# A change to a kernel

A Trainium2 kernel in raw Bass. Each change is traced through the code before it is run; then its result is given, and at the end why.

## The inputs

From the reference program:

~~~python
D_MODEL = 1024
BATCH = 1
SEQ = 2048
DEPTH = 1
DEC_BATCH = 1
DEC_SEQ = 32
PAST_LEN = 1024
CHUNK = 64
D_MIX = D_MODEL
ML_HEADS = 4
ML_DIM = 128
ML_WIDTH = ML_HEADS * ML_DIM
SB_HEADS = 8
SB_DIM = 64
SB_WIDTH = SB_HEADS * SB_DIM
Q_BLOCK = 128
D_FF = 2816
CONV_W = 3
EPS = 1e-6
SPLIT_SIZES = (ML_WIDTH, ML_WIDTH, ML_WIDTH, ML_WIDTH, ML_HEADS, ML_HEADS, SB_WIDTH, SB_WIDTH, SB_WIDTH)
D_IN = 4 * ML_WIDTH + 2 * ML_HEADS + 3 * SB_WIDTH
kernel_name = "hymba_mlstm_stickbreaking_convffn_step"
_drawn_inputs = setup_inputs
def setup_inputs(seed: int = 0) -> dict:
    key = jax.random.key(seed)
    ks = jax.random.split(key, 32)
    nrm = lambda k, shape: jax.random.normal(k, shape, jnp.float32)
    return {
        "x_prompt": nrm(ks[0], (BATCH, SEQ, D_MODEL)),
        "x_sample": nrm(ks[1], (DEC_BATCH, DEC_SEQ, D_MODEL)),
        "c_prompt": nrm(ks[2], (BATCH, D_MODEL)),
        "c_sample": nrm(ks[3], (DEC_BATCH, D_MODEL)),
        "state_mlstm_c": 0.1 * nrm(ks[4], (DEPTH, DEC_BATCH, ML_HEADS, ML_DIM, ML_DIM)),
        "state_mlstm_n": 0.5 * nrm(ks[5], (DEPTH, DEC_BATCH, ML_HEADS, ML_DIM)),
        "state_mlstm_m": 0.5 * nrm(ks[6], (DEPTH, DEC_BATCH, ML_HEADS)),
        "cache_sb_k": nrm(ks[7], (DEPTH, DEC_BATCH, PAST_LEN, SB_HEADS, SB_DIM)),
        "cache_sb_v": nrm(ks[8], (DEPTH, DEC_BATCH, PAST_LEN, SB_HEADS, SB_DIM)),
        "state_ffn_conv": nrm(ks[9], (DEPTH, DEC_BATCH, CONV_W - 1, 2 * D_FF)),
        "w_ada": 0.5 * D_MODEL ** -0.5 * nrm(ks[10], (DEPTH, D_MODEL, 6 * D_MODEL)),
        "b_ada": 0.01 * nrm(ks[11], (DEPTH, 6 * D_MODEL)),
        "norm1_w": 1.0 + 0.02 * nrm(ks[12], (DEPTH, D_MODEL)),
        "w_in": D_MODEL ** -0.5 * nrm(ks[13], (DEPTH, D_MODEL, D_IN)),
        "b_ig": 0.1 * nrm(ks[14], (DEPTH, ML_HEADS)),
        "b_fg": 3.0 + 0.5 * nrm(ks[15], (DEPTH, ML_HEADS)),
        "ml_norm_w": 1.0 + 0.02 * nrm(ks[16], (DEPTH, ML_HEADS, ML_DIM)),
        "sb_q_norm_w": 1.0 + 0.02 * nrm(ks[17], (DEPTH, SB_DIM)),
        "sb_k_norm_w": 1.0 + 0.02 * nrm(ks[18], (DEPTH, SB_DIM)),
        "sb_out_norm_w": 1.0 + 0.02 * nrm(ks[19], (DEPTH, SB_WIDTH)),
        "w_out": D_MIX ** -0.5 * nrm(ks[20], (DEPTH, D_MIX, D_MODEL)),
        "norm2_w": 1.0 + 0.02 * nrm(ks[21], (DEPTH, D_MODEL)),
        "w_up": D_MODEL ** -0.5 * nrm(ks[22], (DEPTH, D_MODEL, 2 * D_FF)),
        "w_conv": CONV_W ** -0.5 * nrm(ks[23], (DEPTH, CONV_W, 2 * D_FF)),
        "b_conv": 0.01 * nrm(ks[24], (DEPTH, 2 * D_FF)),
        "w_down": D_FF ** -0.5 * nrm(ks[25], (DEPTH, D_FF, D_MODEL)),
    }
def setup_inputs(seed=0):
    import zlib
    import numpy as np
    out = dict(_drawn_inputs(seed))
    spreads = {}
    factors = {'cache_sb_k': 4.362,
     'b_fg': 2.693,
     'ml_norm_w': 8.0,
     'sb_q_norm_w': 8.0,
     'sb_k_norm_w': 2.823,
     'sb_out_norm_w': 8.0,
     'norm2_w': 2.784,
     'b_conv': 8.0}
    for name, (base, spread) in spreads.items():
        noise = np.random.default_rng([zlib.crc32(name.encode()), seed]).standard_normal(out[name].shape)
        drawn = base * np.exp(spread * noise) if base else spread * noise
        out[name] = __import__('jax').numpy.asarray(drawn.astype(out[name].dtype))
    for name, factor in factors.items():
        out[name] = (out[name] * factor).astype(out[name].dtype)
    return out
~~~

## The kernel

This version passes the check below. Parts that the changes do not touch are left out, as marked.

~~~python
from contextlib import ExitStack
import itertools
import numpy as np
import concourse.bass as bass
from concourse import mybir
F32 = mybir.dt.float32
F32R = mybir.dt.float32r
ACT = mybir.ActivationFunctionType
ALU = mybir.AluOpType
AX = mybir.AxisListType
P = 128
D = 1024
KD = D // P
SEQ, DEC, PAST = 2048, 32, 1024
NPT = SEQ // P
NT = NPT + 1
TOK = NT * P
MH, MD = 4, 128
SH, SD = 8, 64
W5 = 512
# ... lines 21 to 25 left out
NMOD = 2 * KD
# ... lines 27 to 33 left out
def at_least(eng, sem, value):
    if not (isinstance(value, int) and value <= 0):
        eng.wait_ge(sem, value)
def tok(t):
    return bass.ds(t * P, P)
class Kernel:
# ... lines 40 to 42 left out
    def sem(self, name):
        self.nsem += 1
        self.own.append(self.nc.alloc_semaphore(f"{name}_{self.nsem}"))
        return self.own[-1]
# ... lines 47 to 50 left out
    def sems(self, *names):
        return [self.sem(n) for n in names]
# ... lines 53 to 55 left out
def sbuf(nc, ctx, name, shape, dt=F32):
    return ctx.enter_context(nc.sbuf_tensor(name, shape, dt))
def psum(nc, ctx, name, shape):
    return ctx.enter_context(nc.psum_tensor(name, shape, F32))
# ... lines 60 to 66 left out
def turns_of_four(eng, body):
    for t in range(4):
        body(Turn(t, t, 0))
    with eng.Fori(1, NPT // 4 - 1) as q:
        for j in range(4):
# ... lines 72 to 78 stand in the diff
    for dst, which, flip in ((K[:, b], 1, 0), (Q[:, b, 0], 0, 0), (Q[:, b, 1], 0, 1)):
        for half in range(2):
            yield dst[half * SD:(half + 1) * SD], d["qk_T"][which, half ^ flip, h, :, 0:SEQ]
def front(k, c, gc, dec, Q, K):
# ... lines 83 to 88 left out
    NR, NW, NS, NB, NX = 2, 12, 3, 4, 3
    AHEAD = NW - KD
    BY_ACT = 4
    HN = MH * NT
    last = NT - 1
    spans = [(n * W5, W5) for n in range(SEQ // W5)] + [(SEQ, P)]
    thirds = ((0, 172), (172, 342), (342, W5))
    c_in = k.sem("c_loaded")
# ... lines 97 to 103 stand in the diff
    raw_in = [k.sem(f"w_raw_loaded{n}") for n in range(NR)]
    w_low_dve = k.sem("w_low_by_dve")
    w_high, w_low, w_used, summed, taken = k.sems("w_high", "w_low", "w_used", "projected", "psum_taken")
    stored = [k.sem(f"proj_stored{n}") for n in range(NS)]
# ... lines 108 to 110 left out
    turn_stored = [k.sem("turn_stored0"), k.sem("turn_stored1")]
    sample_copied, sample_joined = k.sems("sample_copied", "sample_joined")
    first_in = k.sem("first_head_loaded")
    wg_high, wg_low, gates_summed, gates_taken, pad_stored = k.sems(
        "wg_high", "wg_low", "gates_summed", "gates_taken", "pad_stored")
    gates_stored = [k.sem(f"gates_stored{n}") for n in range(3)]
# ... lines 117 to 123 left out
    with ExitStack() as s:
        with ExitStack() as early:
            h_plain = [sbuf(nc, early, f"h1_plain{n}", [P, KD, TOK]) for n in range(2)]
# ... lines 127 to 153 stand in the diff
        block = s.enter_context(nc.Block())
        ada = h_plain[1][:, :, 0:4 * W5]
        bias, rows = h_plain[0][0:2, 0, 0:4 * W5], h_plain[0][0:2, 1, 0:4 * W5]
        x = lambda t: xs[:, t % NX]
        junk = xs[:, NX]
        xT = lambda t: R[:, 2 * (t % 2):2 * (t % 2) + 2].rearrange("p b n -> p (b n)")
        which = lambda t: slice(int(t == NPT), int(t == NPT) + 1)
        h_raw = lambda t: h_plain[1][:, :, tok(t)]
# ... lines 162 to 165 left out
        grow = lambda n: turnbuf[0:HN, n // 4, n % 4 * P:(n % 4 + 1) * P].bitcast(F32)
        IG, FG, AB, LF, B, RUN, M, U, G, W0, W1, W2 = (grow(n) for n in range(12))
        init, cut_b = ends[:, 0], ends[:, 1]
        end_a, end_b, end_m, before = (row[0:1, 0:HN].rearrange("o (h n) -> o h n", n=NT) for row in (FG, AB, LF, W1))
# ... lines 170 to 173 left out
        def weight(q, part):
            slot = q % NW
            return ring[:, slot, part] if slot < KD else late[:, slot - KD, part]
# ... lines 177 to 184 left out
        def _(sp):
            def load_x(t):
                at_least(sp, x_turned, t - NX + 1)
                sp.dma_start(x(t), d["x_all"][tok(t), :]).then_inc(x_in[t % NX], 16)
            def load_w(q):
                g, kk = divmod(q, KD)
                if q >= NR:
                    low_ready(sp, q - NR)
                sp.dma_start(raw[:, q % NR], d["w_in7"][ORDER[g], kk * P:(kk + 1) * P, :]).then_inc(raw_in[q % NR], 16)
            def store(n):
# ... lines 195 to 199 left out
                sp.dma_start(d["proj_out"][ORDER[g], tok(t), :], stage[:, n % NS]).then_inc(stored[n % NS], 16)
            def load_first_head():
# ... lines 202 to 205 left out
                for q in range(NQ - NR, NQ):
                    low_ready(sp, q)
                for n, (dst, src) in enumerate(head_parts(d, Q, K, 0)):
# ... lines 209 to 222 stand in the diff
                store(t)
                if t == last - 2:
                    for q in range(KD + NR, NW):
                        load_w(q)
            for q in range(NW, 2 * KD):
                load_w(q)
            for g in range(1, NG):
                for t in range(NT):
                    if t % 2 == 0 and t // 2 < AHEAD + NR and g + 1 < NG:
                        load_w((g + 1) * KD + t // 2)
                    if t == last and g + 1 < NG:
                        for kk in range(AHEAD + NR, KD):
                            load_w((g + 1) * KD + kk)
# ... lines 236 to 242 left out
        def _(act):
            copy = lambda to, at: nc.scalar.activation(to, at, ACT.Copy)
            def spread(t):
                act.wait_ge(x_in[t % NX], 16 * (t // NX) + 16)
                at_least(act, x_scaled, t - NX + 1)
                nc.scalar.activation(junk, x(t), ACT.Square, accum_out=st[:, t % NX, 0:1]).then_inc(squared, 1)
                act.wait_ge(squared, t + 1)
                nc.scalar.activation(st[:, t % NX, 1:2], st[:, t % NX, 0:1], ACT.Sqrt, bias=c["eps"][:],
                                     scale=1.0 / D).then_inc(std1_ready, 1)
            def split(q):
                act.wait_ge(raw_in[q % NR], 16 * (q // NR) + 16)
# ... lines 254 to 261 left out
                copy(weight(q, 0), raw[:, q % NR]).then_inc(w_high, 1)
            def shift(t):
# ... lines 264 to 271 left out
                copy(hH[:, :, tok(t)], h_raw(t)).then_inc(h_high, 1)
            def take(n):
# ... lines 274 to 284 left out
                copy(stage[:, n % NS], acc[:, n % NB]).then_inc(sample_copied, 1)
# ... lines 286 to 292 left out
            def take_turned(m):
# ... lines 294 to 297 left out
                copy(qH(m), pT).then_inc(turn_taken, 1)
# ... lines 299 to 312 left out
            act.dma_start(bias, d["b_ada"][:, 0:4 * W5].to_broadcast([2, 4 * W5])).then_inc(small_in, 16)
            act.dma_start(n1[:], d["norm1_T"]).then_inc(small_in, 16)
            act.dma_start(c["norm2"][:], d["norm2_T"]).then_inc(small_in, 16)
            act.dma_start(wg[:], d["w_gate"].rearrange("(k p) n -> p k n", p=P)).then_inc(small_in, 16)
# ... lines 317 to 331 stand in the diff
                        split(q)
                take(t)
                if t + 2 < NT:
                    shift(t + 2)
                if t + 4 < NT:
                    spread(t + 4)
            for q in range(NW, 2 * KD):
                split(q)
            for g in range(1, NG):
                for t in range(NT):
# ... lines 342 to 345 left out
                    if t == last and g + 1 < NG:
# ... lines 347 to 358 left out
        def _(dve):
            v = nc.vector
            def scale_rows(t):
                dve.wait_ge(std1_ready, t + 1)
                v.reciprocal(st[:, t % NX, 2:3], st[:, t % NX, 1:2]).then_inc(rstd1_ready, 1)
                dve.wait_ge(rstd1_ready, t + 1)
                v.tensor_scalar(x(t), x(t), st[:, t % NX, 2:3], None, ALU.mult).then_inc(x_scaled, 1)
# ... lines 366 to 371 left out
            def gate_log():
# ... lines 373 to 381 left out
                v.scalar_tensor_tensor(out=LF, in0=FG, scalar=0.0, in1=AB, op0=ALU.min, op1=ALU.subtract).then_inc(lf_ready, 1)
# ... lines 383 to 385 left out
            def gate_ends():
                dve.wait_ge(ends_turned, 1)
                v.tensor_copy(flat(end_a), R[0:1, 0, 0:HN]).then_inc(ends_taken, 1)
                v.tensor_copy(flat(end_b), R[0:1, 0, P:P + HN]).then_inc(ends_taken, 1)
# ... lines 390 to 403 left out
            def gate_rows():
                dve.wait_ge(before_turned, 1)
                v.tensor_copy(gcol[:, 0:1], R[0:HN, 1, 0:1]).then_inc(before_taken, 1)
                dve.wait_ge(before_taken, 1)
                v.scalar_tensor_tensor(out=M, in0=B, scalar=gcol[:, 0:1], in1=RUN, op0=ALU.add, op1=ALU.max).then_inc(m_ready, 1)
                v.tensor_tensor(G, IG, B, ALU.subtract).then_inc(u_ready, 1)
                dve.wait_ge(m_ready, 1)
                v.tensor_tensor(U, B, M, ALU.subtract).then_inc(u_ready, 1)
                dve.wait_ge(u_ready, 2)
                v.tensor_copy(gcol[:, 1:2], U[:, P - 1:P]).then_inc(dl_ready, 1)
            def gate_columns():
                dve.wait_ge(w_ready, 3)
                v.tensor_scalar(dd[:], c["ident"][0:HN, 0:HN], W0[:, P - 1:P], -1.0, ALU.mult, ALU.mult).then_inc(diag_ready, 1)
                dve.wait_ge(w_turned, 1)
                for q in range(3):
                    src = R[:, 2, q * P:q * P + HN].rearrange("p (h n) -> p n h", h=MH)
                    v.tensor_copy(gc[:, :, q, :], src).then_inc(cols_taken, 1)
                dve.wait_ge(dec_summed, 1)
                v.tensor_copy(dec[:], R[:, 3, 0:HN].rearrange("p (h n) -> p n h", h=MH)).then_inc(cols_taken, 1)
            def turned_low(m):
                dve.wait_ge(turn_taken, m + 1)
                at_least(dve, low_stored, 16 * m)
                v.tensor_tensor(qL, pT, qH(m).bitcast(F32), ALU.subtract).then_inc(turn_low, 1)
            def split_lows(g):
                for q in range((g + 1) * KD, (g + 2) * KD):
                    if by_dve(q):
                        dve.wait_ge(w_high, q + 1)
                        v.tensor_tensor(weight(q, 1), raw[:, q % NR], weight(q, 0).bitcast(F32), ALU.subtract).then_inc(w_low_dve, 1)
            def join_sample(g):
# ... lines 433 to 437 left out
                v.tensor_tensor(at, at, acc[DEC:2 * DEC, n % NB], ALU.add).then_inc(taken if ORDER[g] != 4 else sample_joined, 1)
            def norm(m):
                n = FIRST + m
                if n % NT == last:
                    join_sample(n // NT)
                part = stage[:, n % NS]
                heads = part.rearrange("p (h e) -> p h e", e=SD)
                dve.wait_ge(taken, n + 1)
                v.tensor_tensor(sq[:, m % 2], part, part, ALU.mult).then_inc(squares, 1)
                dve.wait_ge(squares, m + 1)
                v.tensor_reduce(nst[:, m % 2, 0], sq[:, m % 2].rearrange("p (h e) -> p h e", e=SD), AX.X,
                                ALU.add).then_inc(reduced, 1)
                dve.wait_ge(std_ready, m + 1)
                v.reciprocal(nst[:, m % 2, 2], nst[:, m % 2, 1]).then_inc(rstd_ready, 1)
                dve.wait_ge(rstd_ready, m + 1)
                v.tensor_tensor(heads, heads, nst[:, m % 2, 2].unsqueeze(2).to_broadcast([P, SH, SD]),
                                ALU.mult).then_inc(scaled, 1)
                dve.wait_ge(scaled, m + 1)
                g = m // NT
# ... lines 457 to 467 stand in the diff
                for e, (a, b) in enumerate(thirds):
                    at = slice(n * W5 + a, n * W5 + b)
                    op = v.tensor_tensor(rows[:, at], acc[32 * e:32 * e + 2, n, a:b], bias[:, at], ALU.add)
                op.then_inc(rows_ready, 1)
            dve.wait_ge(mod_turned, 1)
            v.tensor_copy(c["mod"][:, 0:NMOD], acc[:, 0, 0:2 * NMOD].rearrange("p (j c) -> p j c", c=2)).then_inc(mod_ready, 1)
            dve.wait_ge(mod_ready, 1)
            v.tensor_scalar(c["A1"][:], c["mod"][:, KD:2 * KD, :], 1.0, None, ALU.add).then_inc(lead, 1)
            dve.wait_ge(lead, 1)
            v.tensor_tensor(c["A1"][:], c["A1"][:], n1[:].unsqueeze(2).to_broadcast([P, KD, 2]), ALU.mult).then_inc(scale1, 1)
# ... lines 478 to 483 stand in the diff
                if t + 3 < NT:
                    scale_rows(t + 3)
            join_sample(0)
            for n, (a, w) in enumerate(spans):
# ... lines 488 to 510 left out
        def _(pool):
            g_ = nc.gpsimd
            def split_low(q):
                pool.wait_ge(w_high, q + 1)
                g_.tensor_tensor(weight(q, 1), raw[:, q % NR], weight(q, 0).bitcast(F32), ALU.subtract).then_inc(w_low, 1)
            def low(t):
                pool.wait_ge(h_high, t + 1)
                to = hL[:, :, tok(t)] if t < NPT else hH[:, :, SEQ + DEC:SEQ + 2 * DEC]
                own = tok(t) if t < NPT else slice(SEQ, SEQ + DEC)
                g_.tensor_tensor(to, h_plain[1][:, :, own], hH[:, :, own].bitcast(F32), ALU.subtract).then_inc(h_low, 1)
# ... lines 521 to 580 left out
            for g in range(1, NG):
                for t in range(NT):
# ... lines 583 to 589 left out
                    if t == last and g + 1 < NG:
# ... lines 591 to 598 left out
        def _(pe):
            mm_, turn_ = nc.tensor.matmul, nc.tensor.transpose
# ... lines 601 to 604 left out
                for kk in range(KD):
                    op = turn_(xT(t)[:, kk * P:(kk + 1) * P], x(t)[:, kk * P:(kk + 1) * P], c["ident"][:])
                op.then_inc(x_turned, 1)
# ... lines 608 to 615 stand in the diff
                    op.then_inc(mod_summed, 1)
                pe.wait_ge(rows_ready, 4)
                for j in range(NMOD):
                    op = turn_(acc[:, 0, 2 * j:2 * j + 2], rows[:, j * P:(j + 1) * P], c["ident"][0:2, 0:2])
                op.then_inc(mod_turned, 1)
            def project(n):
# ... lines 622 to 637 stand in the diff
                pe.wait_ge(wg_low, 1)
                pe.wait_ge(dve_part, NT)
                pe.wait_ge(act_part, NT)
                for n, (a, w) in enumerate(spans):
                    at_least(pe, gates_taken, 2 * n - 6)
                    w = min(w, SEQ + DEC - a)
                    low, at = (hL, a) if a < SEQ else (hH, a + DEC)
                    for kk in range(KD):
                        at_k = kk // 4 * 64 + kk % 4 * 8
                        both = wgHL[:].rearrange("p a b n -> p (a b n)")[:, at_k:at_k + 40]
                        mm_(R[0:40, n % 4, 0:w], both, hH[:, kk, a:a + w], start=(kk == 0), stop=False,
                            skip_group_check=True)
                        op = mm_(R[0:8, n % 4, 0:w], both[:, 0:8], low[:, kk, at:at + w], start=False, stop=(kk == KD - 1),
                                 skip_group_check=True)
                    op.then_inc(gates_summed, 1)
            def turn_ends():
                pe.wait_ge(run_ready, 2)
                turn_(R[0:1, 0, 0:HN], RUN[:, P - 1:P], c["ident"][0:HN, 0:HN])
                turn_(R[0:1, 0, P:P + HN], B[:, P - 1:P], c["ident"][0:HN, 0:HN]).then_inc(ends_turned, 1)
            def turn_before():
                pe.wait_ge(before_ready, 2)
                turn_(R[0:HN, 1, 0:1], flat(before), c["ident"][0:1, 0:1]).then_inc(before_turned, 1)
            def turn_weights():
# ... lines 661 to 665 left out
                mm_(R[:, 3, 0:HN], c["nones"][0:HN, :], dd[:], start=True, stop=True).then_inc(dec_summed, 1)
# ... lines 667 to 694 left out
def attention(k, c, Q, K, rows0, LG0, RU0):
    nc, d = k.nc, k.d
    W4, NPB1 = 4, NPB + 1
    PROMPT, SAMPLE, KEYS, QUERIES = range(4)
# ... lines 699 to 731 left out
    before = lambda h: sum(items[n][0] == SAMPLE or items[n][1] < h for n in scored if items[n][0] != SAMPLE or h > 3)
    NZ, NX, RB, RS, RA, RC, RO = 3, 2, 4, 8, 8, 4, 4
    qk_in = [k.sem("qk_loaded0"), k.sem("qk_loaded1")]
    rest_in = k.sem("later_keys_loaded")
    v_in = [k.sem("v_loaded0"), k.sem("v_loaded1")]
# ... lines 737 to 741 left out
    taken = [k.sem("turned_taken_by_act"), k.sem("turned_taken_by_dve")]
    stored = [k.sem(f"o_stored{n}") for n in range(RO)]
    rows0_set, rows0_in = k.sems("first_rows_set", "first_rows_loaded")
    with ExitStack() as s:
        S = sbuf(nc, s, "aS", [P, RS, W5])
        C = sbuf(nc, s, "aC", [P, RC, SEQ + 1])
        A = sbuf(nc, s, "aA", [P, RA, W5])
        of = sbuf(nc, s, "aof", [P, RO, 2 * SD])
        OT = sbuf(nc, s, "aOT", [P, 2, 2 * P])
        xq = sbuf(nc, s, "bxq", [P, W5])
        xk = sbuf(nc, s, "bxk", [P, NPB1, W5])
# ... lines 753 to 758 stand in the diff
        sbuf(nc, s, "ak_place", [P, 2 * SEQ])
        halves = sbuf(nc, s, "ahalves", [P, SD])
        far_s = sbuf(nc, s, "bfar", [P, 4, DEC], F32R)
        ofs = sbuf(nc, s, "bof", [P, 2, 4 * SD])
        Z = psum(nc, s, "a_z", [P, NZ, W5])
        X = psum(nc, s, "a_x", [P, NX, W5])
# ... lines 765 to 776 left out
        def last(n):
# ... lines 778 to 791 left out
        def part(ring, depth, n):
# ... lines 793 to 805 left out
        def _(sp):
            def load(h):
                if h == 0:
                    load_values(h)
                    rest = slice(2 * W5, SEQ)
                    for dst, src in itertools.islice(head_parts(d, Q, K, 0), 2):
                        sp.dma_start(dst[:, rest].bitcast(F32), src[:, rest]).then_inc(rest_in, 16)
                else:
                    at_least(sp, z_ready, before(h - 1))
                    for dst, src in head_parts(d, Q, K, h):
                        sp.dma_start(dst.bitcast(F32), src).then_inc(qk_in[h % 2], 16)
# ... lines 817 to 822 left out
            def load_sample():
                own = tok(NPT)
                sp.dma_start(xq[:], d["proj_out"][5, own, :]).then_inc(past_k_in, 16)
                for x, g, cache, sem in ((xk, 6, "past_k", past_k_in), (vs, 3, "past_v", past_v_in)):
                    sp.dma_start(x[:, 0:NPB], d[cache].rearrange("(b p) n -> p b n", p=P)).then_inc(sem, 16)
                    sp.dma_start(x[:, NPB], d["proj_out"][g, own, :]).then_inc(sem, 16)
                sp.wait_ge(sample_set, 3)
                sp.wait_ge(rows0_set, 2)
                for n in range(3):
                    sp.dma_start(rows0[:, n].rearrange("p h e -> p (h e)"), d["proj_out"][n, tok(0), :]).then_inc(rows0_in, 16)
                sp.dma_start(LG0[0:1], d["ug_d"][0:1, :, tok(0)]).then_inc(rows0_in, 16)
                sp.dma_start(RU0[1:2], d["ug_d"][1:2, :, tok(0)]).then_inc(rows0_in, 16)
                sp.dma_start(d["o_d"][SEQ + DEC:, :], ofs[0:P - DEC].rearrange("p h n -> p (h n)")).then_inc(sample_stored, 16)
            def store(n):
                kind, h, i, g = items[n]
                sp.wait_ge(o_taken, both(n) + 1)
                if kind == PROMPT:
                    p = prompt_duo(n) % RO
                    for e, row_ in enumerate(duos[h][names[both(n)][2]]):
                        sp.dma_start(d["o_d"][tok(row_), h * SD:(h + 1) * SD], of[:, p, e * SD:(e + 1) * SD]).then_inc(stored[p], 16)
# ... lines 843 to 858 left out
            for n in range(RO):
                sp.wait_ge(stored[n], 16 * SH * NPT // RO)
# ... lines 861 to 880 left out
        def _(act):
            def passing(n, m):
                act.wait_ge(z_ready, m + 1)
                at_least(act, left_ready, m - RB + 1)
                nc.scalar.activation(part(B, RB, n), part(Z, NZ, n), ACT.Sigmoid, scale=-1.0).then_inc(pass_ready, 1)
            def stopping(n, m):
                if m >= RS:
                    act.wait_ge(turned, scored[m - RS] + 1)
                nc.scalar.activation(part(S, RS, n), part(Z, NZ, n), ACT.Sigmoid).then_inc(stop_ready, 1)
# ... lines 890 to 949 left out
        def _(pool):
# ... lines 951 to 955 left out
            nc.gpsimd.memset(LG0[:], 1.0).then_inc(rows0_set, 1)
            nc.gpsimd.memset(RU0[:], 1.0).then_inc(rows0_set, 1)
# ... lines 958 to 964 left out
        def _(pe):
# ... lines 966 to 991 left out
            def turn(n):
                kind, a, i, g = items[n]
                if kind in (KEYS, QUERIES):
                    pe.wait_ge(past_k_in, 48)
                    src, parts = (xk[:, a] if kind == KEYS else xq), 4
                else:
                    pe.wait_ge(w_ready, rank[n] + 1)
                    src, parts = part(S, RS, n), len(blocks(n))
# ... lines 1000 to 1004 left out
            def av(n, m):
# ... lines 1006 to 1014 left out
                weight = part(A, RA, n)
# ... lines 1016 to 1030 left out
            def turn_out(n, m):
# ... lines 1032 to 1038 left out
                for e, row_ in enumerate(duos[h][names[both(n)][2]]):
                    used = slice(0, SD if row_ == 0 else P)
                    mm = nc.tensor.matmul(O[:, both(n) % 2, 2 * P + e * SD:2 * P + (e + 1) * SD], OT[used, p % 2, e * P:(e + 1) * P],
                                          halves[used], start=True, stop=True, skip_group_check=True)
                mm.then_inc(out_turned, 1)
            for n in steps:
                every(turn, n - 3)
                scores(turn_out, n - 8)
                scores(z, n + 4)
                scores(batch, n - 6)
def mlstm_output_ffn(k, c, gc, dec, rows0, LG0, RU0, upL, o3, res2, y2):
    nc, d = k.nc, k.d
    MA = MD + 1
    qkv_in = [k.sem("qkv_loaded0"), k.sem("qkv_loaded1")]
    ug_in = [k.sem("ug_loaded0"), k.sem("ug_loaded1")]
    stored = [k.sem("h_stored0"), k.sem("h_stored1")]
    (ones_ready, state_in, k_scaled, q_weighted, v_ready, vw_ready, turned, q_taken, k_taken, qw_taken, d_ready, s_ready,
# ... lines 1056 to 1061 left out
    w_in = [k.sem("w_ada_loaded0"), k.sem("w_ada_loaded1")]
    wo_in = [k.sem("w_out_loaded0"), k.sem("w_out_loaded1")]
# ... lines 1064 to 1068 left out
    y_in = [k.sem(f"tile_loaded{n}") for n in range(4)]
    res_in = [k.sem("residual_loaded0"), k.sem("residual_loaded1")]
    x1_stored = [k.sem("x1_stored0"), k.sem("x1_stored1")]
    h2_stored = [k.sem("h2_stored0"), k.sem("h2_stored1")]
# ... lines 1073 to 1079 left out
    NV = 5
# ... lines 1081 to 1091 left out
    NR = 8
# ... lines 1093 to 1096 left out
    raw_in = [k.sem("w_up_loaded0"), k.sem("w_up_loaded1")]
    h_in = [k.sem(f"h2_loaded{n}") for n in range(NV)]
    row_in = [k.sem(f"w_down_loaded{n}") for n in range(NR)]
    act_in = [k.sem(f"act_loaded{n}") for n in range(3)]
    x_in = [k.sem("x1_loaded0"), k.sem("x1_loaded1")]
    y_stored = [k.sem("y_stored0"), k.sem("y_stored1")]
    second_low = [k.sem("second_w_low_even"), k.sem("second_w_low_odd")]
# ... lines 1104 to 1108 left out
    groups_in = [k.sem(f"w_down_group_loaded{n}") for n in range(5)]
# ... lines 1110 to 1114 left out
    with ExitStack() as s:
# ... lines 1116 to 1118 left out
        with ExitStack() as over:
            xT = psum(nc, over, "exT", [P, D])
            yT = psum(nc, over, "eyT", [P, D])
            acc = psum(nc, over, "eacc", [P, 2, D])
# ... lines 1123 to 1155 left out
        o_at = lambda j: o3[:] if j == 3 else o[:, j]
# ... lines 1157 to 1160 left out
        with ExitStack() as over:
# ... lines 1162 to 1165 left out
        with ExitStack() as over:
            yH = sbuf(nc, over, "eyH", [P, 2, KD, P], F32R)
            yL = sbuf(nc, over, "eyL", [P, 2, KD, P], F32R)
            gate = sbuf(nc, over, "egate", [P, 2, D])
            mix = sbuf(nc, over, "emix", [P, 2, D])
            res = sbuf(nc, over, "ex", [P, 2, D])
            xn = sbuf(nc, over, "exn", [P, 2, D])
            h2 = sbuf(nc, over, "eh2", [P, 2, KD, P])
            h[0] = sbuf(nc, over, "fh0", [P, 2, KD, WT], F32R)
            raw = sbuf(nc, over, "fraw", [P, 2, KD, P])
            upH = sbuf(nc, over, "fwH", [P, 2, KD, P], F32R)
        with ExitStack() as over:
            sbuf(nc, over, "fskip5", [P, LATER])
            freed[0] = sbuf(nc, over, "dfreed0", [P, RANGE], F32R)
            rows18 = sbuf(nc, over, "drows18", [P, 2, 2, W5], F32R)
            down_gate = sbuf(nc, over, "dgate", [P, 2, D])
        with ExitStack() as over:
            sbuf(nc, over, "fskip6", [P, LATER])
            freed_plain[0] = sbuf(nc, over, "dfreed_plain0", [P, RANGE])
            rows18_plain = sbuf(nc, over, "drows18_plain", [P, 2, 2, W5])
        wa = sbuf(nc, s, "mwa", [P, 2, KD, 2 * P])
        mod_rows = sbuf(nc, s, "mmod_rows", [2, NM * P])
        x = [rows0, sbuf(nc, s, "mx1", [P, 3, MH, MD])]
        LG = [LG0, sbuf(nc, s, "mLG1", [2, MH, P])]
        RU = [RU0, sbuf(nc, s, "mRU1", [2, MH, P])]
        ks = sbuf(nc, s, "mks", [P, 2, MH, MD])
# ... lines 1192 to 1194 left out
        T = sbuf(nc, s, "mT", [P, 2, 3, MH, P])
# ... lines 1196 to 1223 left out
        hH = [h[w][:, 0] for w in range(NV)]
        hL = [h[w][:, 1] for w in range(NV)]
# ... lines 1226 to 1255 left out
        def cols(n):
# ... lines 1257 to 1259 left out
        def _(sp):
            def load(i):
                at_least(sp, y_turned, i.t - 3)
                sp.dma_start(y[:, i.j, 0:W5], d["h_d"][tok(i.t), :]).then_inc(y_in[i.j], 16)
                sp.dma_start(y[:, i.j, W5:], d["o_d"][tok(i.t), :]).then_inc(y_in[i.j], 16)
                sp.dma_start(o_at(i.j), d["proj_out"][4, tok(i.t), :]).then_inc(y_in[i.j], 16)
            def residual(i):
                at_least(sp, x1_ready, i.t - 1)
                sp.dma_start(res[:, i.u], d["x_all"][tok(i.t), :]).then_inc(res_in[i.u], 16)
# ... lines 1269 to 1293 left out
            def store_tiles(a, b, sem):
                sp.dma_start(d["act_d"][a:b, :, LAST, :].rearrange("t p e -> p t e"),
                             V[:, 0, a * P:b * P].rearrange("p (t e) -> p t e", e=P)).then_inc(sem, 16)
# ... lines 1297 to 1300 left out
            def second_row(kk):
                if kk >= NR:
                    sp.wait_ge(second_low[kk % 2], (kk - NR) // 2 + 1)
                sp.dma_start(ring[kk % NR], d["w_down"][kk * P:(kk + 1) * P, W5:]).then_inc(row_in[kk % NR], 16)
# ... lines 1305 to 1307 left out
            def load_x(n):
                at_least(sp, out_ready, n - 1)
                sp.dma_start(res2[:, n % 2], d["x1_d"][tok(n % NT), cols(n)]).then_inc(x_in[n % 2], 16)
            def load_h(w):
                for u in range(2):
                    sp.wait_ge(h2_stored[u], 16 * len(range(u, covered(w), 2)))
                sp.dma_start(hL[w].bitcast(F32), d["h2_d"][:, :, window(w)]).then_inc(h_in[w], 16)
            sp.dma_start(C[1][:], d["c_init"]).then_inc(state_in, 16)
            sp.dma_start(mod_rows[:], d["b_ada"][:, NMOD * P:].to_broadcast([2, NM * P])).then_inc(bias_in, 16)
            def body(t, u, r, first):
# ... lines 1318 to 1321 left out
                for n in range(3):
                    sp.dma_start(x[u][:, n].rearrange("p h e -> p (h e)"), d["proj_out"][n, tok(t), :]).then_inc(qkv_in[u], 16)
                sp.wait_ge(ones_ready, 2)
                sp.dma_start(LG[u][0:1], d["ug_d"][0:1, :, tok(t)]).then_inc(ug_in[u], 16)
                sp.dma_start(RU[u][1:2], d["ug_d"][1:2, :, tok(t)]).then_inc(ug_in[u], 16)
# ... lines 1327 to 1352 left out
            for n in range(2):
                src = d["mods"][n:n + 1, (2 * KD - NMOD) * P:(3 * KD - NMOD) * P]
                sp.dma_start(gate[:, n], src.to_broadcast([P, D])).then_inc(gate_in, 16)
# ... lines 1356 to 1393 left out
            for n in range(2):
                src = d["mods"][n:n + 1, (5 * KD - NMOD) * P:(6 * KD - NMOD) * P]
                sp.dma_start(down_gate[:, n], src.to_broadcast([P, D])).then_inc(down_gate_in, 16)
# ... lines 1397 to 1419 left out
        def _(pool):
            def pair(i, after):
                for j in range(2):
                    pool.wait_ge(w_high, 2 * i + j + 1)
                    at_least(pool, up_done, after[j])
                    nc.gpsimd.tensor_tensor(upL[:, j], raw[:, j], upH[:, j].bitcast(F32), ALU.subtract).then_inc(w_low, 1)
            def store_y(n):
                w, b = act_of(n)[1], n % 2
                pool.wait_ge(out_ready, n + 1)
                pool.dma_start(d["y_out"][tok(n % NT), cols(n)], y2[:, b]).then_inc(y_stored[b], 16)
# ... lines 1430 to 1473 left out
        def _(act):
            def spread(i):
                act.wait_ge(y_in[i.j], 48 * i.q + 48)
                at_least(act, rstd_ready, i.t - 3)
                for h in range(MH + 1):
                    span = slice(h * MD, (h + 1) * MD) if h < MH else slice(W5, D)
                    op = nc.scalar.activation(sq[:, span], y[:, i.j, span], ACT.Square, accum_out=st[:, i.j, 0, h:h + 1])
                op.then_inc(summed, 1)
                act.wait_ge(summed, i.t + 1)
                nc.scalar.activation(st[:, i.j, 2, 0:MH], st[:, i.j, 0, 0:MH], ACT.Sqrt, bias=c["eps"][:], scale=1.0 / MD)
                nc.scalar.activation(st[:, i.j, 2, MH:MH + 1], st[:, i.j, 0, MH:MH + 1], ACT.Sqrt, bias=c["eps"][:],
                                     scale=1.0 / W5).then_inc(std_ready, 1)
# ... lines 1486 to 1496 left out
            def scale_rows(i):
                act.wait_ge(inverse_ready, i.t + 1)
                at_least(act, x1_turned, i.t - 1)
                nc.scalar.activation(xn[:, i.u], mix[:, i.u], ACT.Copy, scale=xst[:, i.u, 2:3]).then_inc(x1_scaled, 1)
# ... lines 1501 to 1633 left out
        def _(dve):
# ... lines 1635 to 1879 left out
            for n in range(ND):
# ... lines 1881 to 1887 left out
                if n == SWITCH - 2:
                    for kk in range(1, NF, 2):
                        dve.wait_ge(second_high, kk + 1)
                        hi, lo = row(kk)
                        v.tensor_tensor(lo, ring[kk % NR], hi.bitcast(F32), ALU.subtract).then_inc(second_low[1], 1)
# ... lines 1893 to 1895 left out
        def _(pe):
# ... lines 1897 to 1904 left out
            def tile_slot(i):
# ... lines 1906 to 1912 left out
                passes = ((yH, wH), (yH, wL)) if sample(i) else ((yH, wH), (yL, wH), (yH, wL))
                for half in range(2):
                    cols = slice(half * W5, (half + 1) * W5)
# ... lines 1916 to 1946 left out
            def down(n):
# ... lines 1948 to 1950 left out
                for kk in range(NF):
# ... lines 1952 to 1959 left out
                    passes = ((0, hi), (0, lo)) if t == NPT else ((0, hi), (1, hi), (0, lo))
# ... lines 1961 to 2001 left out
            def numerator(chunk):
                t, u, r = chunk
                last = isinstance(t, int) and t == NPT
# ... lines 2005 to 2049 left out
            for q, (w, j) in enumerate(by_range()):
                pe.wait_ge(h_low, w + 1)
# ... lines 2052 to 2076 left out
def build(nc, dram):
    with ExitStack() as ctx:
# ... lines 2079 to 2084 left out
        k.scratch("x1_d", [TOK, D])
        k.scratch("h2_d", [P, KD, TOK])
        k.scratch("act_d", [NT, P, NF, P])
        k.scratch("gates_d", [8, TOK])
# ... lines 2089 to 2094 left out
        gc = sbuf(nc, ctx, "gate_cols", [P, NT, 3, MH])
        dec = sbuf(nc, ctx, "decay", [P, NT, MH])
        with ExitStack() as over:
            sbuf(nc, over, "under", [P, UNDER])
            Q = sbuf(nc, over, "aq", [P, 2, 2, SEQ], F32R)
            sbuf(nc, over, "between", [P, BETWEEN])
            K = sbuf(nc, over, "ak", [P, 2, SEQ], F32R)
        front(k, c, gc, dec, Q, K)
        k.end_phase()
        with ExitStack() as over:
            upL = sbuf(nc, over, "fwL", [P, 2, KD, P], F32R)
            o3 = sbuf(nc, over, "eo3", [P, W5])
        with ExitStack() as over:
            res2 = sbuf(nc, over, "dx", [P, 2, W5])
            y2 = sbuf(nc, over, "dy", [P, 2, W5])
        rows0 = sbuf(nc, ctx, "mx0", [P, 3, MH, MD])
        LG0 = sbuf(nc, ctx, "mLG0", [2, MH, P])
        RU0 = sbuf(nc, ctx, "mRU0", [2, MH, P])
        attention(k, c, Q, K, rows0, LG0, RU0)
        k.end_phase()
        mlstm_output_ffn(k, c, gc, dec, rows0, LG0, RU0, upL, o3, res2, y2)
        k.end_phase()
OUTS = {
    "y_out": [TOK, D],
    "conv_out": [2, 4 * NF, P],
    "m_out": [2, MH, 1],
    "c_out": [2, P, MH, MD + 1],
    "proj_out": [7, TOK, W5],
}
def layout(i):
# ... lines 2125 to 2127 left out
    cols = lambda a, n: f(np.asarray(a).reshape(n, P).T)
# ... lines 2129 to 2180 left out
~~~

## The check

Each version is built for the chip and then run in the instruction-level simulator with its race detector on. The run must end, and the outputs must be finite and agree with the reference within bounds. A version can fail by a data race, a semaphore race, a deadlock, NaN or inf, wrong values, a read of memory that it has not written, or a refusal by the build. The simulator fills memory that was never written with NaN and refuses most reads of bytes that still belong to an earlier tile.

## Change 1, to the kernel above

~~~diff
--- before.py
+++ after.py
@@ -72,7 +72,7 @@
             body(Turn(4 * q + j, j, q))
     for t in range(NPT - 4, NT):
         body(Turn(t, t % 4, t // 4))
-UNDER = 2 * KD * TOK + 4
+UNDER = 2 * KD * TOK + P
 BETWEEN = KD * W5
 def head_parts(d, Q, K, h):
     b = h % 2
@@ -97,7 +97,7 @@
     small_in, zero, sig_ready, silu_ready, mod_summed, rows_ready, mod_turned, mod_ready, lead, scale1 = k.sems(
         "small_loaded", "constants_set", "sigmoid_ready", "silu_ready", "mod_summed", "mod_rows_ready", "mod_turned",
         "mod_ready", "scale_plus_one", "scale_ready")
-    ada_in = [k.sem(f"w_ada_loaded{n}") for n in range(4)]
+    ada_in = [k.sem(f"w_ada_loaded{n}") for n in range(16)]
     x_in = [k.sem(f"x_loaded{n}") for n in range(NX)]
     squared, std1_ready, rstd1_ready, x_scaled, x_turned, act_part, dve_part, h_high, h_low = k.sems(
         "x_squared", "x_std", "x_rstd", "x_scaled", "x_turned", "h_act_part", "h_dve_part", "h_high", "h_low")
@@ -127,27 +127,29 @@
             xs = sbuf(nc, early, "px", [P, NX + 1, D])
         hH = sbuf(nc, s, "h1H", [P, KD, TOK], F32R)
         hL = sbuf(nc, s, "h1L", [P, KD, TOK], F32R)
-        sbuf(nc, s, "pspare", [P, 4])
+        sbuf(nc, s, "pspare", [P, P])
         late = sbuf(nc, s, "plate", [P, NW - KD, 2, W5], F32R)
         ring = sbuf(nc, s, "pring", [P, KD, 2, W5], F32R)
         raw = sbuf(nc, s, "praw", [P, NR, W5])
         stage = sbuf(nc, s, "pstage", [P, NS, W5])
         turnbuf = sbuf(nc, s, "pturn", [P, 3, W5], F32R)
-        nst = sbuf(nc, s, "pnst", [P, 2, 3, SH])
         nw = sbuf(nc, s, "pnw", [P, 2, SD])
         st = sbuf(nc, s, "pst", [P, NX, 3])
-        cT = sbuf(nc, s, "pcT", [P, KD, 2])
-        sg = sbuf(nc, s, "psg", [P, KD, 2])
         n1 = sbuf(nc, s, "pn1", [P, KD])
         wg = sbuf(nc, s, "pwg", [P, KD, 8])
         wgHL = sbuf(nc, s, "pwgHL", [P, 2, 2, 4 * 8], F32R)
         gb = sbuf(nc, s, "pgb", [HN, 2])
         gcol = sbuf(nc, s, "pgcol", [HN, 2])
         ones = sbuf(nc, s, "pones", [HN, P])
-        dd = sbuf(nc, s, "pdd", [HN, HN])
         ends = sbuf(nc, s, "pends", [1, 2, MH, NT])
         m0 = sbuf(nc, s, "pm0", [1, MH])
         m_end = sbuf(nc, s, "pm_end", [1, 2, MH])
+        with ExitStack() as over:
+            cT = sbuf(nc, over, "pcT", [P, KD, 2])
+            sg = sbuf(nc, over, "psg", [P, KD, 2])
+        nst = sbuf(nc, s, "pnst", [P, 2, 3, SH])
+        with ExitStack() as over:
+            dd = sbuf(nc, over, "pdd", [HN, HN])
         pad = sbuf(nc, s, "ppad", [8, P - DEC])
         acc = psum(nc, s, "pacc", [P, NB, W5])
         R = psum(nc, s, "pR", [P, 4, W5])
@@ -209,14 +211,19 @@
                     at = slice(0, 2 * W5 if n < 2 else SEQ)
                     sp.dma_start(dst[:, at].bitcast(F32), src[:, at]).then_inc(first_in, 16)
             sp.dma_start(cT[:], d["c_T"]).then_inc(c_in, 16)
-            for t in range(NX):
+            for t in range(NX - 1):
                 load_x(t)
             src = d["w_ada"].rearrange("(k p) n -> p k n", p=P)
-            first_weights = ((0, 1), (), (2, 3), range(4, KD + NR))
             for n in range(4):
-                sp.dma_start(ada[:, :, n * W5:(n + 1) * W5], src[:, :, n * W5:(n + 1) * W5]).then_inc(ada_in[n], 16)
-                for q in first_weights[n]:
-                    load_w(q)
+                cols = slice(n * W5, (n + 1) * W5)
+                for e in range(4):
+                    two = slice(2 * e, 2 * e + 2)
+                    sp.dma_start(ada[:, two, cols], src[:, two, cols]).then_inc(ada_in[4 * n + e], 16)
+                load_w(2 * n)
+                load_w(2 * n + 1)
+            load_x(NX - 1)
+            for q in range(KD, KD + NR):
+                load_w(q)
             for t in range(NT):
                 if t + NX < NT:
                     load_x(t + NX)
@@ -317,15 +324,16 @@
             act.wait_ge(c_in, 16)
             nc.scalar.activation(sg[:], cT[:], ACT.Sigmoid).then_inc(sig_ready, 1)
             act.wait_ge(zero, 9)
-            for t in range(NX):
+            for t in range(NX - 1):
                 spread(t)
-            act.wait_ge(small_in, 64)
-            copy(wgHL[:, :, 0], wg[:].rearrange("p (a k) n -> p a (k n)", a=2)).then_inc(wg_high, 1)
             for q in range(KD):
                 split(q)
             for t in range(2):
                 shift(t)
-            spread(NX)
+            for t in range(NX - 1, NX + 1):
+                spread(t)
+            act.wait_ge(small_in, 64)
+            copy(wgHL[:, :, 0], wg[:].rearrange("p (a k) n -> p a (k n)", a=2)).then_inc(wg_high, 1)
             for t in range(NT):
                 if t == last - 1:
                     for q in range(KD, NW):
@@ -457,11 +465,8 @@
                 v.tensor_tensor(heads, heads, nw[:, g:g + 1, :].to_broadcast([P, SH, SD]), ALU.mult).then_inc(weighted, 1)
             dve.wait_ge(sig_ready, 1)
             v.tensor_tensor(c["silu_c"][:], cT[:], sg[:], ALU.mult).then_inc(silu_ready, 1)
-            for t in range(NX):
+            for t in range(NX - 1):
                 scale_rows(t)
-            dve.wait_ge(wg_high, 1)
-            v.tensor_tensor(wgHL[:, :, 1], wg[:].rearrange("p (a k) n -> p a (k n)", a=2), wgHL[:, :, 0].bitcast(F32),
-                            ALU.subtract).then_inc(wg_low, 1)
             dve.wait_ge(small_in, 64)
             for n in range(4):
                 dve.wait_ge(mod_summed, n + 1)
@@ -478,6 +483,10 @@
             dve.wait_ge(scale1, 1)
             for t in range(2):
                 shift(t)
+            scale_rows(NX - 1)
+            dve.wait_ge(wg_high, 1)
+            v.tensor_tensor(wgHL[:, :, 1], wg[:].rearrange("p (a k) n -> p a (k n)", a=2), wgHL[:, :, 0].bitcast(F32),
+                            ALU.subtract).then_inc(wg_low, 1)
             for t in range(NT):
                 if t + 2 < NT:
                     shift(t + 2)
@@ -608,8 +617,9 @@
             def modulate():
                 pe.wait_ge(silu_ready, 1)
                 for n in range(4):
-                    pe.wait_ge(ada_in[n], 16)
                     for kk in range(KD):
+                        if kk % 2 == 0:
+                            pe.wait_ge(ada_in[4 * n + kk // 2], 16)
                         for e, (a, b) in enumerate(thirds):
                             op = mm_(acc[32 * e:32 * e + 2, n, a:b], c["silu_c"][:, kk, :], ada[:, kk, n * W5 + a:n * W5 + b],
                                      start=(kk == 0), stop=(kk == KD - 1))
@@ -622,16 +632,19 @@
                 g, t = divmod(n, NT)
                 at_least(pe, taken, n - NB + 1)
                 if g == 0:
-                    pe.wait_ge(h_low, t + 1)
+                    pe.wait_ge(*((h_high, 1) if t == 0 else (h_low, t + 1)))
                 passes = ((hH, 0), (hL, 0), (hH, 1)) if t < NPT else ((hH, 0), (hH, 1))
-                for kk in range(KD):
+                order = [(kk, *p) for kk in range(KD) for p in passes]
+                if n == 0:
+                    order = [p for p in order if p[1] is hH] + [p for p in order if p[1] is hL]
+                for j, (kk, h, w) in enumerate(order):
                     q = g * KD + kk
-                    if t == 0:
+                    if t == 0 and w == 0 and h is hH:
                         low_ready(pe, q)
-                    for part, (h, w) in enumerate(passes):
-                        op = mm_(acc[:, n % NB], h[:, kk, tok(t)], weight(q, w), start=(kk == 0 and part == 0),
-                                 stop=(kk == KD - 1 and part == len(passes) - 1))
-                    if t == last and kk < KD - 1:
+                    if n == 0 and h is hL and kk == 0:
+                        pe.wait_ge(h_low, 1)
+                    op = mm_(acc[:, n % NB], h[:, kk, tok(t)], weight(q, w), start=(j == 0), stop=(j == len(order) - 1))
+                    if t == last and kk < KD - 1 and w == 1:
                         op.then_inc(w_used, 1)
                 op.then_inc(summed, 1)
             def gates():
@@ -753,6 +766,7 @@
         qs = sbuf(nc, s, "bq", [P, SH // 2, P])
         ks = sbuf(nc, s, "bk", [P, SH // 2, NPB1 * P])
         vs = sbuf(nc, s, "bv", [P, NPB1, W5])
+        sbuf(nc, s, "apad", [P, P - 8])
         sbuf(nc, s, "aq_place", [P, 4 * SEQ])
         V = sbuf(nc, s, "av", [P, 2, NPT, SD])
         B = sbuf(nc, s, "aB", [P, RB, W5])
@@ -1046,7 +1060,7 @@
                 scores(turn_out, n - 8)
                 scores(z, n + 4)
                 scores(batch, n - 6)
-def mlstm_output_ffn(k, c, gc, dec, rows0, LG0, RU0, upL, o3, res2, y2):
+def mlstm_output_ffn(k, c, gc, dec, rows0, LG0, RU0, raw, o3, rows18, rows18_plain):
     nc, d = k.nc, k.d
     MA = MD + 1
     qkv_in = [k.sem("qkv_loaded0"), k.sem("qkv_loaded1")]
@@ -1172,17 +1186,19 @@
             xn = sbuf(nc, over, "exn", [P, 2, D])
             h2 = sbuf(nc, over, "eh2", [P, 2, KD, P])
             h[0] = sbuf(nc, over, "fh0", [P, 2, KD, WT], F32R)
-            raw = sbuf(nc, over, "fraw", [P, 2, KD, P])
+            sbuf(nc, over, "fspare", [P, P])
             upH = sbuf(nc, over, "fwH", [P, 2, KD, P], F32R)
+            upL = sbuf(nc, over, "fwL", [P, 2, KD, P], F32R)
         with ExitStack() as over:
             sbuf(nc, over, "fskip5", [P, LATER])
             freed[0] = sbuf(nc, over, "dfreed0", [P, RANGE], F32R)
-            rows18 = sbuf(nc, over, "drows18", [P, 2, 2, W5], F32R)
+            sbuf(nc, over, "dspare", [P, P])
             down_gate = sbuf(nc, over, "dgate", [P, 2, D])
+            res2 = sbuf(nc, over, "dx", [P, 2, W5])
+            y2 = sbuf(nc, over, "dy", [P, 2, W5])
         with ExitStack() as over:
             sbuf(nc, over, "fskip6", [P, LATER])
             freed_plain[0] = sbuf(nc, over, "dfreed_plain0", [P, RANGE])
-            rows18_plain = sbuf(nc, over, "drows18_plain", [P, 2, 2, W5])
         wa = sbuf(nc, s, "mwa", [P, 2, KD, 2 * P])
         mod_rows = sbuf(nc, s, "mmod_rows", [2, NM * P])
         x = [rows0, sbuf(nc, s, "mx1", [P, 3, MH, MD])]
@@ -2102,17 +2118,20 @@
         front(k, c, gc, dec, Q, K)
         k.end_phase()
         with ExitStack() as over:
-            upL = sbuf(nc, over, "fwL", [P, 2, KD, P], F32R)
+            raw = sbuf(nc, over, "fraw", [P, 2, KD, P])
             o3 = sbuf(nc, over, "eo3", [P, W5])
         with ExitStack() as over:
-            res2 = sbuf(nc, over, "dx", [P, 2, W5])
-            y2 = sbuf(nc, over, "dy", [P, 2, W5])
+            sbuf(nc, over, "dlead", [P, 16])
+            rows18 = sbuf(nc, over, "drows18", [P, 2, 2, W5], F32R)
+        with ExitStack() as over:
+            sbuf(nc, over, "dlead_plain", [P, 16])
+            rows18_plain = sbuf(nc, over, "drows18_plain", [P, 2, 2, W5])
         rows0 = sbuf(nc, ctx, "mx0", [P, 3, MH, MD])
         LG0 = sbuf(nc, ctx, "mLG0", [2, MH, P])
         RU0 = sbuf(nc, ctx, "mRU0", [2, MH, P])
         attention(k, c, Q, K, rows0, LG0, RU0)
         k.end_phase()
-        mlstm_output_ffn(k, c, gc, dec, rows0, LG0, RU0, upL, o3, res2, y2)
+        mlstm_output_ffn(k, c, gc, dec, rows0, LG0, RU0, raw, o3, rows18, rows18_plain)
         k.end_phase()
 OUTS = {
     "y_out": [TOK, D],
~~~

### Trace

1. Hunks in order.
- `UNDER` goes from `+ 4` to `+ P`.
- `ada_in` goes from 4 to 16 semaphores.
- `pspare` becomes `[P, P]`. `cT` and `sg` come to share bytes with `nst`, and `dd` with `pad`.
- sp: two x tiles first, `w_ada` in 16 pieces, weights 0 to 7 interleaved, then x tile 2, then weights 8 and 9.
- act: two spreads, the splits, two shifts, spreads 2 and 3, then the gate weight copy.
- dve: `scale_rows(2)` and the `wgHL` low half move after the first two shifts.
- pe: `modulate` waits per pair of `kk`; `project` reorders the passes of n = 0.
- attention: `apad` of `P - 8` floats.
- last phase: `raw` and `rows18` move to the region shared with `rows0`, `LG0`, `RU0`; `upL`, `res2`, `y2` move into the phase; two spares are added.

2. Does Q still lie where `late` and `ring` lie? hH and hL take 2·8·2176 = 34816 floats and `pspare` 128, so `late` starts at 34944 and Q at `UNDER` = 34944. Q is 8192 floats, `BETWEEN` 4096, K 4096. On the front side late is 4096 and ring 8192, so raw + stage + turnbuf = 1024 + 1536 + 1536 = 4096 is K exactly. Both sides move together.

3. Does attention's placeholder reach the same offset? After gc and dec: rows0 1536, LG0 512, RU0 512, S 4096, C 4·2049 = 8196, A 4096, of 512, OT 512, xq 512, xk 4608, qs 512, ks 4608, vs 4608. The sum is 34820, and 120 more gives 34940 against 34944. Resolved: C is 32784 bytes, 16 past a multiple of 32. If each tensor is rounded up to 32 bytes, C gives 8200 floats and the sum is 34944. The old code agrees under both rules: 34820 against 34816 + 4 unrounded, 34824 on both sides rounded. `P - 8` is right only with rounding, which no printed line shows. V + B = 2048 + 2048 still equals `BETWEEN`.

4. xs against late. xs covers 34816 to 38912, four slots of 1024. Late slot s formerly started 4 floats into xs slot s and spilled 4 into the next; now it starts 128 in and spills 128. Slot 3 touches only junk, in both. The same pairs overlap, so the waits needed are the same; ring at 39040 is clear of xs.

5. cT and sg (64 bytes each) under nst (192 bytes). cT is read by act's Sigmoid and by dve's `silu_c` multiply. nst is first written in `norm`, dve's `tensor_reduce`, far later on dve. dve waits `sig_ready` before its multiply, and `silu_ready`, `mod_summed` return through pe, so its completion precedes. act's write of `nst[:, :, 1]` follows `reduced`. Closed.

6. dd (68 floats on 68 partitions) under pad (96 floats on 8 partitions). dd is written in `gate_columns` after `w_ready`, which derives from the gate rows. Those rows include the padded columns of `gates_d`, so they need `pad_stored`; the wait itself is in left-out lines. dve writes all of `dd[:]` before pe reads it.

7. Space in front. 34944 + 12288 + 4096 = 51328 floats, and the listed small tensors add about 760. That is near 208.4 KB, plus gc and dec at 1088 bytes, plus constants in left-out lines. Against about 212,800 bytes the margin cannot be formed. Growth is 124 floats (496 bytes, or 480 rounded), less 128 for cT and sg and 272 or 288 for dd: 64 to 96 bytes net. Attention ends at 52032 floats, below front's end.

8. Does the new sp order stall? `load_w(q)` for q ≥ 2 waits on low q−2. Trip n = 0 loads weights 0 and 1 freely; n = 1 loads 2 and 3 after lows 0 and 1; n = 3 loads 6 and 7 after lows 4 and 5. act reaches split(0) after spreads 0 and 1, needing of the x tiles only 0 and 1. `load_x(2)` has threshold 0 on `x_turned`. Weights 8 and 9 need lows 6 and 7, all before act's shifts. No dependence on pe appears except later ones.

9. Can spreads 2 and 3 block? act's `shift(0)` needs modulation, which needs 16 ada pieces and `small_in` on dve. Those pieces precede weights 6 and 7 or interleave with weights whose lows are already possible. spread(3) waits on x tile 3, whose load needs `x_turned` ≥ 1 from tile 0, and on `x_scaled` ≥ 1. dve does scale_rows 0, 1, modulation, shifts 0 and 1, scale_rows(2), then waits `wg_high`. act gives that after spread(3), which needs nothing later from dve. The dve loop then does shift(2) and scale_rows(3). pe cannot need tile 2 turned before `modulate`, since `xT(2)` reuses tile 0's R banks. `gates` waits `dve_part` = NT, so a late `wg_low` suits it.

10. modulate: `ada_in[4n + kk//2]` at kk = 0, 2, 4, 6 gives 4n to 4n+3, matching pieces of rows 2e and 2e+1. Each semaphore has one DMA and a wait of 16, the full count. The Trainium skill's DMA page says only the full 16 means all landed. The h_raw writes over ada come after modulation.

11. project(0). `pe.wait_ge(*(h_high, 1))` is two arguments; act's copy into `hH[:, :, tok(0)]` increments it. Order: 16 hH passes, then 8 hL passes. `low_ready(q)` fires at (hH, 0) for each kk before its low half is read, and `h_low` ≥ 1 before the first hL read. start at j = 0, stop at j = 23: one group in bank 0. Bank 0's earlier modulation reads are ordered through `mod_ready` and the shift. For t = last, `w == 1` occurs once per kk, so `w_used` still gets 7 per group. For g = 2, t = 0, the wait again precedes the first use.

12. Last phase. Old pairing: upL with res2/y2 at the base (2048 floats each). In the phase, h0, raw, upH stood opposite freed0, rows18, dgate. New pairing: spare, upH, upL opposite spare, dgate, dx + dy, with raw and rows18 at the base. Sizes agree: 128, 2048, 2048. So each overlay keeps its partner, if LATER + RANGE ends with h0; those are left out.

13. raw at the base covers rows0 and LG0 (0 to 2048). Its loads are now DMA writes there. Do they wait until rows0's last reader (chunk t = 16, slot 0) is done? The loads and their waits are in left-out lines. `o3` at 2048 to 2560 already lies over RU0 and is loaded on sp in the output part, but that does not by itself order raw. This stays open.

14. rows18 starts 16 floats in and ends at 2064, so it overlaps the first 16 floats of o3. o3 is read in the output tiles, before the h tiles that feed the up projection; rows18 needs raw finished, which comes later. Names: `raw`, `rows18`, `rows18_plain` are parameters, `upL`, `res2`, `y2` are locals defined before the functions using them.

15. Weighing. No printed line yields a fault. The open points are the raw loads over rows0 (a race if unguarded), the rounding behind `P - 8`, and 64 to 96 bytes in front. The riskiest new access visible is pe's read of `hH` tile 0 ahead of `h_low`, closed by `copy(hH[:, :, tok(t)], h_raw(t)).then_inc(h_high, 1)`. The forecast is a pass, with a data race as the chief alternative.

Verdict before the run: it passes the check (chance of passing: 73 in 100).

### Result

The version passed the check.

## Why change 1 passed

A near version failed with a data race:

~~~text
RaceCondition: Single-core race (core 0)
WRITE(aB) without proper synchronization with prior op READ(ak) which is PE instruction #3287, but this WRITE is only synchronized with PE instructions through #3283.
Prior Instruction I-11715 :  PE Matmult wait:S[stop_ready_114]>=3 out=[dt.float32@a_z_set+1024:[[1536, 128], [1, 512]]] in=[dt.float32r@ak_set:[[4096, 128], [1, 512]], dt.float32r@aq_set+512:[[8192, 128], [1, 128]]] start_tensor_calc=True stop_tensor_calc=False tile_size=(128, 128) tile_position=(0, 0) 
[cut]
~~~

From that version to this one (the hunks that bear on the fault; 4 others are left out):

~~~diff
--- before.py
+++ after.py
@@ -767,5 +767,5 @@
         ks = sbuf(nc, s, "bk", [P, SH // 2, NPB1 * P])
         vs = sbuf(nc, s, "bv", [P, NPB1, W5])
-        sbuf(nc, s, "apad", [P, P - 4])
+        sbuf(nc, s, "apad", [P, P - 8])
         sbuf(nc, s, "aq_place", [P, 4 * SEQ])
         V = sbuf(nc, s, "av", [P, 2, NPT, SD])
~~~

The change could break most easily where attention rebuilds front's map by sums. `Q` and `K` are allocated over `under` and `between`, and attention must put `aq_place` and `ak_place` on the same bytes.

`UNDER = 2 * KD * TOK + P` puts `Q` at 34944 floats. From `rows0` through `vs` the raw sizes sum to 34820. `C` is 8196 floats, 32784 bytes; rounded up to 32 bytes it takes 8200, so the sum is 34824. `P - 8` is 120 floats, 480 bytes, a multiple of 32: 34824 + 120 = 34944. `V` and `B` (2048 each) then fill `BETWEEN` = 4096 exactly, and `aB` ends where `ak` begins.

In the near version `P - 4` is 496 bytes, taken as 512, or 128 floats: `aq_place` starts at 34952, and `aB` runs 8 floats into `ak`. The message names that pair: WRITE(aB) against a PE READ(ak). Without rounding, `P - 4` would give exactly 34944 and no overlap, so the message supports the rounding.

The rule, that each tensor takes whole 32-byte units per partition, is inferred from the message and the sums; no line of the kernel prints it. The passing kernel before the change had no pad: 34816 + 4, rounded to 34824, met the same 34824. Four other hunks between the two versions are not printed; the message's racing pair is `aB` and `ak`, and the printed `apad` line alone accounts for that overlap.

The trace in hindsight. Step 3 decided it: it found `P - 8` right only if tensors are rounded to 32 bytes, and left that rounding unproved. The near version's message now supports it.

Step 4 is false in "formerly started 4 floats into xs slot s and spilled 4": a 16-byte `pspare` takes 32 bytes, so the figure was 8. The overlapping pairs stay the same.

Step 9's place of `modulate` in PE's order, step 6's `pad_stored` wait and step 13's `raw` loads rested on left-out lines. Step 7's space total could not be formed. The pass settles that front fits and, for the simulator, that the `raw` loads over `rows0` raise no race; on a chip this is not run.

To carry over. Where a raw Bass change pads one phase so that a placeholder lands on another phase's tensor, sum every tensor at its allocated size, rounded to 32 bytes here, and check that the last tensor before the shared one ends exactly at its start.
